# A change to a kernel

A Trainium2 kernel in Tile for eight cores. Each change is traced through the code before it is run; then its result is given, and at the end why.

## The inputs

From the reference program:

~~~python
D_MODEL = 1024
BATCH = 1
SEQ = 256
DEPTH = 2
MIX_WIDTH = D_MODEL
POOL_WIDTH = MIX_WIDTH // 2
POOL_WINDOWS = (2, 4, 8, 16)
N_POOL_GROUPS = len(POOL_WINDOWS)
POOL_GROUP = POOL_WIDTH // N_POOL_GROUPS
ATTN_WIDTH = MIX_WIDTH - POOL_WIDTH
HEAD_DIM = 64
N_HEADS = ATTN_WIDTH // HEAD_DIM
N_KV_HEADS = 2
GQA_GROUP = N_HEADS // N_KV_HEADS
WINDOW = 128
BLOCK = 128
Q_OFF = POOL_WIDTH
K_OFF = Q_OFF + N_HEADS * HEAD_DIM
V_OFF = K_OFF + N_KV_HEADS * HEAD_DIM
IN_WIDTH = V_OFF + N_KV_HEADS * HEAD_DIM
N_KEYS = 128
N_EXPERTS = N_KEYS * N_KEYS
PEER_HEADS = 8
PEER_TOPK = 16
D_KEY = 256
D_HALF = D_KEY // 2
PEER_CHUNK = 128
RMS_EPS = 1e-6
N_MOD = 6
kernel_name = "hybrid_pool_swa_peer_adaln_trunk"
_drawn_inputs = setup_float32
def setup_float32(seed: int = 0) -> dict:
    key = jax.random.key(0)
    ks = jax.random.split(key, 20)
    f32 = jnp.float32
    nrm = lambda k, shape, s: jax.random.normal(k, shape, f32) * s
    return {
        "x": nrm(ks[0], (BATCH, SEQ, D_MODEL), 1.0),
        "c": nrm(ks[1], (BATCH, D_MODEL), 1.0),
        "w_ada": nrm(ks[2], (DEPTH, D_MODEL, N_MOD * D_MODEL), 0.5 * D_MODEL ** -0.5),
        "b_ada": nrm(ks[3], (DEPTH, N_MOD * D_MODEL), 0.02),
        "norm1_g": 1.0 + nrm(ks[4], (DEPTH, D_MODEL), 0.05),
        "norm2_g": 1.0 + nrm(ks[5], (DEPTH, D_MODEL), 0.05),
        "w_in": nrm(ks[6], (DEPTH, D_MODEL, IN_WIDTH), D_MODEL ** -0.5),
        "pool_w": nrm(ks[7], (DEPTH, N_POOL_GROUPS, POOL_GROUP, POOL_GROUP), POOL_GROUP ** -0.5),
        "pool_scale": 1.0 + nrm(ks[8], (DEPTH, POOL_WIDTH), 0.1),
        "q_norm_g": 1.0 + nrm(ks[9], (DEPTH, HEAD_DIM), 0.05),
        "k_norm_g": 1.0 + nrm(ks[10], (DEPTH, HEAD_DIM), 0.05),
        "attn_sinks": nrm(ks[11], (DEPTH, N_HEADS), 0.5),
        "mix_norm_g": 1.0 + nrm(ks[12], (DEPTH, MIX_WIDTH), 0.05),
        "w_out": nrm(ks[13], (DEPTH, MIX_WIDTH, D_MODEL), MIX_WIDTH ** -0.5),
        "peer_wq": nrm(ks[14], (DEPTH, D_MODEL, PEER_HEADS * D_KEY), D_MODEL ** -0.5),
        "peer_subkeys": nrm(ks[15], (DEPTH, 2, N_KEYS, D_HALF), D_HALF ** -0.5),
        "peer_u": nrm(ks[16], (DEPTH, N_EXPERTS, D_MODEL), D_MODEL ** -0.5),
        "peer_v": nrm(ks[17], (DEPTH, N_EXPERTS, D_MODEL), PEER_HEADS ** -0.5),
    }
def setup_float32(seed=0):
    import zlib
    import numpy as np
    out = dict(_drawn_inputs(seed))
    spreads = {}
    factors = {'norm2_g': 3.08, 'q_norm_g': 5.081, 'k_norm_g': 5.027, 'attn_sinks': 8.0}
    for name, (base, spread) in spreads.items():
        noise = np.random.default_rng([zlib.crc32(name.encode()), seed]).standard_normal(out[name].shape)
        drawn = base * np.exp(spread * noise) if base else spread * noise
        out[name] = __import__('jax').numpy.asarray(drawn.astype(out[name].dtype))
    for name, factor in factors.items():
        out[name] = (out[name] * factor).astype(out[name].dtype)
    return out
def setup_inputs():
    return {k: jnp.asarray(v).astype(jnp.bfloat16) for k, v in setup_float32(0).items()}
~~~

## The kernel

This version passes the check below. Parts that the changes do not touch are left out, as marked.

~~~python
import numpy as np
from concourse import mybir
import concourse.bass as bass
AF = mybir.ActivationFunctionType
ALU = mybir.AluOpType
AX = mybir.AxisListType
BF = mybir.dt.bfloat16
F32 = mybir.dt.float32
F16 = mybir.dt.float16
U32 = mybir.dt.uint32
GROUP = [list(range(8))]
EPS = 1e-6
CORES = ("core_a", "core_b", "hbm")
WINDOWS = (2, 4, 8, 16)
NT = 16
def input_shard_spec():
    return {
        "w_ada": (None, None, CORES),
        "b_ada": (None, CORES),
        "peer_u": (None, CORES, None),
        "peer_v": (None, CORES, None),
    }
def bf16_np(a):
    import ml_dtypes
# ... lines 25 to 39 stand in the diff
        for hh in range(2):
            for q in range(128):
                h, t = q // NT, 128 * hh + NT * r + q % NT
                dist = t - key
# ... lines 44 to 59 stand in the diff
        nxt = []
        for g, n in live:
            done = False
            for _ in range(n):
                try:
                    next(g)
                except StopIteration:
                    done = True
                    break
            if not done:
                nxt.append((g, n))
        live = nxt
# ... lines 72 to 89 stand in the diff
        tc.psum_pool(name="psO", bufs=2) as psO,
    ):
# ... lines 92 to 143 stand in the diff
                big(w_in[l][:, i, :], ins["w_in"][l, 128 * i:128 * i + 128])
        def load_wout(l):
            pw[l] = wp.tile([128, 4, 128], BF, name="pw")
            big(pw[l][:], ins["pool_w"][l].rearrange("g c d -> c g d"))
            w_out[l] = wp.tile([128, 8, 1024], BF, name="w_out")
            for i in range(4):
                big(w_out[l][:, i, :], ins["w_out"][l, 128 * i:128 * i + 128])
            for g in range(2):
                for i in range(2):
                    big(w_out[l][g * 64:(g + 1) * 64, 4 + 2 * i:6 + 2 * i, :],
                        ins["w_out"][l, 512 + g * 256 + 128 * i:640 + g * 256 + 128 * i].rearrange("(h d) n -> d h n", d=64))
        def load_wq(l):
            subk[l] = wp.tile([128, 2, 128], BF, name="subk")
            big(subk[l][:], ins["peer_subkeys"][l].rearrange("p n d -> n p d"))
            wq[l] = wp.tile([128, 8, 2048], BF, name="wq")
            for i in range(8):
                for j in range(2):
                    big(wq[l][:, i, 1024 * j:1024 * j + 1024], ins["peer_wq"][l, 128 * i:128 * i + 128, 1024 * j:1024 * j + 1024])
        def load_v(l):
# ... lines 163 to 205 stand in the diff
        mixg = lambda l: sm[:, 40 + 8 * l:48 + 8 * l]
        psc = lambda l: sm[:, 56 + 4 * l:60 + 4 * l]
        qkg = cp.tile([128, 2], F32, name="qkg")
# ... lines 209 to 219 stand in the diff
                n = cc.remote_dma_broadcast_einops(dst_ap, src_ap, remote_sem=recv, **kw)
                cc.wait_inc(recv, n, acquire=[dst])
        GATHER = dict(repeat="R p f -> S p R f")
        A2A = dict(rearrange="R p S f -> S p R f")
        mod = {}
        def do_mod(l):
            pm = psG.tile([128, 512], F32, name="pg")
            for m in range(6):
                for k in range(8):
                    T_.matmul(pm[:, m:m + 1], wada[l][:, k, m * 128:(m + 1) * 128], cond[:, k:k + 1],
                              start=(k == 0), stop=(k == 7))
            mown = cp.tile([128, 6], F32, name=f"mown{l}")
            V_.tensor_add(mown[:], pm[:, 0:6], sm[:, 64 + 6 * l:70 + 6 * l])
            md = cp.tile([128, 8, 6], F32, name=f"mod{l}")
            exchange(md[:], md[:], mown[:], "mod", **GATHER)
            mf = md[:].rearrange("p r f -> p (r f)")
            A1 = cp.tile([128, 8], F32, name=f"A1_{l}")
            A2 = cp.tile([128, 8], F32, name=f"A2_{l}")
            V_.scalar_tensor_tensor(A1[:], mf[:, 8:16], 1.0, n1g(l), op0=ALU.add, op1=ALU.mult)
            V_.scalar_tensor_tensor(A2[:], mf[:, 32:40], 1.0, n2g(l), op0=ALU.add, op1=ALU.mult)
            mod[l] = dict(B1=mf[:, 0:8], A1=A1[:], g1=mf[:, 16:24], B2=mf[:, 24:32], A2=A2[:], g2=mf[:, 40:48])
            yield
        def bc(ap, n):
            return ap.unsqueeze(2).broadcast_to([128, ap.shape[1], n])
        H = [dict(), dict()]
        for hh in range(2):
            s = H[hh]
            s["qz"] = cp.tile([128, 2, 4, NT], F16, name=f"qz{hh}")
            s["sqz"] = cp.tile([128, 2, 4, NT], BF, name=f"sqz{hh}")
            P_.memset(s["qz"][:], 0.0)
            P_.memset(s["sqz"][:], 0.0)
        def new_hz(hh):
# ... lines 252 to 257 stand in the diff
        for k in range(2):
            S_.activation(xn[:, k, :], xall[:, k, :], AF.Square, accum_out=ssq[:, k:k + 1])
        rsqrt(rx[:], ssq[:], 1.0 / 1024, "x")
        for k in range(2):
            V_.tensor_scalar_mul(xn[:, k, :], xall[:, k, :], rx[:, k:k + 1])
        pt = psT.tile([128, 1024], BF, name="pt")
        for c in range(8):
            T_.transpose(pt[:, 32 * c:32 * c + 32], xown[:, 128 * c:128 * c + 128], ident[0:32, 0:32])
        for hh in range(2):
            xT = sp.tile([128, 8, NT], F32, name=f"xT{hh}")
            V_.tensor_copy(xT[:], pt[:, 0:256].rearrange("p (c h t) -> p c h t", h=2, t=NT)[:, :, hh, :])
            H[hh]["x"] = xT
        sinkr = cp.tile([128, 2], F32, name="sinkr")
        scs = {}
        for hh in range(2):
            scs[hh] = cp.tile([128, 257], F32, name=f"sc{hh}")
        def sinks_prep():
            pg = psG.tile([128, 512], F32, name="pg")
            T_.matmul(pg[:, 0:16], ones[0:1, :], sinks[:], start=True, stop=True)
            sinkp = cp.tile([128, 2, 8], F32, name="sinkp")
            V_.tensor_mul(sinkp[:], pg[:, 0:16].rearrange("p (a h) -> p a h", h=8),
                          hm[:, 0:8].unsqueeze(1).broadcast_to([128, 2, 8]))
            V_.reduce_sum(sinkr[:], sinkp[:], axis=AX.X)
        def h_first(hh):
            hz = new_hz(hh)
            pt = psT.tile([128, 1024], F16, name="pt")
            for c in range(8):
                T_.transpose(pt[:, 128 * c:128 * c + 128], xn[:, hh, c * 128:(c + 1) * 128], id16)
            for c in range(8):
                src = pt[:, 128 * c:128 * c + 128].rearrange("p (r t) -> p r t", t=NT)
                if c % 2 == 0:
                    V_.tensor_scalar(hz[:, 1:9, c, :], src, mod[0]["A1"][:, c:c + 1], mod[0]["B1"][:, c:c + 1],
                                     op0=ALU.mult, op1=ALU.add)
                else:
                    S_.activation(hz[:, 1:9, c, :], src, AF.Identity, bias=mod[0]["B1"][:, c:c + 1],
                                  scale=mod[0]["A1"][:, c:c + 1])
            yield
# ... lines 295 to 301 stand in the diff
            xa = sp.tile([128, 8, NT], F32, name=f"xa{hh}")
            V_.tensor_mul(xa[:], xt, bc(A, NT))
            r = sp.tile([128, NT], F32, name=f"rstd{hh}")
            rsqrt(r[:], p[:, 0:NT], 1.0 / 1024, hh)
            yield
            V_.tensor_mul(xa[:], xa[:], r[:].unsqueeze(1).broadcast_to([128, 8, NT]))
# ... lines 308 to 310 left out
        def M(l, hh):
            s, W = H[hh], w_in[l]
            hz = s["hz"]
            if hh == 0:
                P_.memset(hz[:, 0], 0.0)
                edge = sp.tile([128, 8, NT], F16, name="edge")
                V_.tensor_copy(edge[:], hz[:, 8])
                s["edge"] = edge
            else:
# ... lines 320 to 326 stand in the diff
            S_.activation(sqk[:], pk_[:, 0:128], AF.Square)
            yield
            for g in range(2):
                for hg in range(4):
                    o = 512 + 256 * g + 64 * hg
                    for c in range(8):
                        T_.matmul(pk_[64 * g:64 * g + 64, 256 + NT * hg:256 + NT * hg + NT], W[:, c, o:o + 64], hw[:, c, 1, :],
                                  start=(c == 0), stop=(c == 7))
                ss = slice(64 * g, 64 * g + 64)
                qsrc = pk_[ss, 256:320].rearrange("p (h t) -> p h t", h=4)
# ... lines 337 to 343 stand in the diff
            rsqrt(rr[:], pss[:, 0:3], 1.0 / 64, hh)
            for c in range(8):
                T_.matmul(pk_[:, 128:256], W[:, c, 1152:1280], hz[:, 1:9, c, :], start=(c == 0), stop=(c == 7))
            for g in range(4):
                for c in range(8):
                    T_.matmul(pk_[:, 320 + 32 * g:352 + 32 * g], W[:, c, 128 * g:128 * g + 128],
                              hw[:, c].rearrange("p s t -> p (s t)"), start=(c == 0), stop=(c == 7))
            yield
            rkb = sp.tile([128, 2, 64], F16, name=f"rkb{hh}")
            V_.tensor_copy(rkb[:], rr[:, 0:2].unsqueeze(2).broadcast_to([128, 2, 64]))
            kraw = sp.tile([128, 128], F16, name=f"kraw{hh}")
            S_.copy(kraw[:], pk_[:, 0:128])
            vT = sp.tile([128, 128], F16, name=f"vT{hh}")
            S_.copy(vT[:], pk_[:, 128:256])
            pT = sp.tile([128, 4, 32], F32, name="pT")
            S_.copy(pT[:].rearrange("p g t -> p (g t)"), pk_[:, 320:448])
            T_.matmul(pss[:, 128:256], rkb[:].rearrange("p g d -> p (g d)"), id16, start=True, stop=True)
            KT[hh] = sp.tile([128, 128], F16, name=f"KT{hh}")
            V_.tensor_mul(KT[hh][:], kraw[:], pss[:, 128:256])
            yield
            nk = 128 * (hh + 1)
            for kh in range(hh + 1):
                T_.matmul(pss[:, 256 + 128 * kh:384 + 128 * kh], s["qz"][:].rearrange("p g h t -> p (g h t)"), KT[kh][:],
                          start=True, stop=True)
            pt = psT.tile([128, 1024], F16, name="pt")
            T_.transpose(pt[:, 0:128], vT[:], id16)
            VT[hh] = sp.tile([128, 128], F16, name=f"VT{hh}")
            S_.copy(VT[hh][:], pt[:, 0:128])
            sc = scs[hh]
            V_.tensor_copy(sc[:, nk:nk + 1], sinkr[:, l:l + 1])
            V_.scalar_tensor_tensor(sc[:, 0:nk], pss[:, 256:256 + nk], rr[:, 2:3], bias[:, 128 * hh:128 * hh + nk],
                                    op0=ALU.mult, op1=ALU.add)
            nmx = sp.tile([128, 1], F32, name=f"nmx{hh}")
            V_.tensor_reduce(nmx[:], sc[:, 0:nk + 1], axis=AX.X, op=ALU.max, negate=True)
            yield
            pr = sp.tile([128, 257], F16, name=f"pr{hh}")
            den = sp.tile([128, 1], F32, name=f"den{hh}")
            S_.activation(pr[:, 0:nk + 1], sc[:, 0:nk + 1], AF.Exp, bias=nmx[:], accum_out=den[:])
            a2 = sp.tile([128, 4, 32], F32, name="a2")
            a4 = sp.tile([128, 4, 32], F32, name="a4")
            P_.tensor_add(a2[:, :, 1:32], pT[:, :, 1:32], pT[:, :, 0:31])
            P_.tensor_add(a4[:, 1:4, 3:32], a2[:, 1:4, 3:32], a2[:, 1:4, 1:30])
            P_.tensor_add(a2[:, 2:4, 7:32], a4[:, 2:4, 7:32], a4[:, 2:4, 3:28])
            P_.tensor_add(a4[:, 3, 16:32], a2[:, 3, 16:32], a2[:, 3, 8:24])
            P_.tensor_copy(a4[:, 0:3:2, 16:32], a2[:, 0:3:2, 16:32])
            P_.tensor_mul(a4[:, :, 16:32], a4[:, :, 16:32], inv[:, hh])
            pooled = sp.tile([128, 4, NT], F16, name=f"pooled{hh}")
            P_.tensor_sub(pooled[:], a4[:, :, 16:32], pT[:, :, 16:32])
            yield
            V_.reciprocal(den[:], den[:])
            V_.tensor_scalar_mul(pr[:, 0:nk], pr[:, 0:nk], den[:])
            pt = psT.tile([128, 1024], F16, name="pt")
            for kh in range(hh + 1):
                T_.transpose(pt[:, 128 * kh:128 * kh + 128], pr[:, 128 * kh:128 * kh + 128], id16)
            prT = sp.tile([128, 256], F16, name=f"prT{hh}")
# ... lines 399 to 405 stand in the diff
            for kh in range(hh + 1):
                T_.matmul(po[:, 0:128], VT[kh][:], prT[:, 128 * kh:128 * kh + 128], start=(kh == 0), stop=(kh == hh))
            for g in range(2):
                ss = slice(g * 64, g * 64 + 64)
                V_.tensor_copy(y[ss, 4:8, :], po[ss, g * 64:(g + 1) * 64].rearrange("p (h t) -> p h t", h=4))
            yield
            ysq = sp.tile([128, 8, NT], BF, name=f"ysq{hh}")
            S_.activation(ysq[:], y[:], AF.Square)
            for hf in range(2):
                for c in range(4):
                    T_.matmul(po[:, 256 + NT * hf:256 + NT * hf + NT], ones, ysq[:, 4 * hf + c, :], start=(c == 0), stop=(c == 3))
            V_.tensor_mul(y[:], y[:], bc(mixg(l), NT))
            yield
            ry = sp.tile([128, 2 * NT], F32, name=f"ry{hh}")
            rsqrt(ry[:], po[:, 256:256 + 2 * NT], 1.0 / 512, hh)
            yn = sp.tile([128, 8, NT], F16, name=f"yn{hh}")
# ... lines 422 to 428 stand in the diff
                              start=(k == 0), stop=(k == 7))
            x1 = sp.tile([128, 8, NT], F32, name=f"x1{hh}")
            V_.tensor_mul(x1[:], pm[:, 0:8 * NT].rearrange("p (c t) -> p c t", c=8), bc(mod[l]["g1"], NT))
            V_.tensor_add(x1[:], x1[:], s["x"][:])
            s["x1"] = x1
            yield
            h2 = sp.tile([128, 8, NT], F16, name=f"h2{hh}")
            yield from norm_mod(x1[:], mod[l]["A2"], mod[l]["B2"], h2[:], hh)
            s["h2"] = h2
            h2a = sp.tile([128, 8, 8, NT], F16, name=f"h2a{hh}", tag=f"hx{hh}")
            exchange(h2a[:], h2a[:].rearrange("p r c t -> p r (c t)"), h2[:].rearrange("p c t -> p (c t)"), f"q{hh}", **GATHER)
            s["h2a"] = h2a
        def subkeys(l):
            pt = psT.tile([128, 1024], BF, name="pt")
            for p in range(2):
                T_.transpose(pt[:, 128 * p:128 * p + 128], subk[l][:, p, :], ident)
            subT = sp.tile([128, 256], BF, name="subT")
            S_.copy(subT[:], pt[:, 0:256])
            subk[l] = subT
# ... lines 448 to 454 stand in the diff
                              start=(c == 0), stop=(c == 7))
                if j % 4 == 3:
                    yield
            qb = sp.tile([128, 2, 8, NT], F16, name=f"qb{hh}")
            S_.copy(qb[:].rearrange("p q h t -> p h q t"), pq[:, 0:256].rearrange("p (h q t) -> p h q t", q=2, t=NT))
            pS = psG.tile([128, 512], F32, name="pg")
            for p in range(2):
                T_.matmul(pS[:, 128 * p:128 * p + 128], qb[:, p].rearrange("p h t -> p (h t)"), subk[l][:, 128 * p:128 * p + 128],
                          start=True, stop=True)
            sS = sp.tile([128, 256], F32, name=f"sS{hh}")
            V_.tensor_copy(sS[:], pS[:, 0:256])
            s["sS"] = sS
            yield
        def R(l, hh):
# ... lines 469 to 473 left out
            for p in range(2):
                src, rep = sS[:, 128 * p:128 * p + 128], s2[:, 128 * p:128 * p + 128]
                V_.max(tv[:, p, 0:8], src)
                V_.max_index(ti[:, p, 0:8], tv[:, p, 0:8], src)
                yield
                V_.match_replace(rep, tv[:, p, 0:8], src, -1e30)
# ... lines 480 to 482 left out
            tif = sp.tile([128, 2, 16], F16, name="tif")
            S_.copy(tif[:], ti[:])
            cand = sp.tile([128, 256], F32, name="cand", tag="cand")
            V_.tensor_add(cand[:].rearrange("p (i j) -> p i j", i=16),
                          tv[:, 0, :].unsqueeze(2).broadcast_to([128, 16, 16]),
                          tv[:, 1, :].unsqueeze(1).broadcast_to([128, 16, 16]))
            yield
            bv = sp.tile([128, 16], F32, name="bv")
            bj = sp.tile([128, 16], U32, name="bj")
            c2 = sp.tile([128, 256], F32, name="c2", tag="s2")
            V_.max(bv[:, 0:8], cand[:])
            V_.match_replace(c2[:], bv[:, 0:8], cand[:], -1e30)
            yield
# ... lines 496 to 504 stand in the diff
            yield
            ku = sp.tile([128, 2, 16], U32, name="ku")
            V_.tensor_single_scalar(ku[:, 0, :], bj[:], 4, op=ALU.logical_shift_right)
            V_.tensor_single_scalar(ku[:, 1, :], bj[:], 15, op=ALU.bitwise_and)
            kf = sp.tile([128, 2, 16], F16, name="kf")
            V_.tensor_copy(kf[:], ku[:])
            yield
            L = sp.tile([128, 2, 16, 16], F16, name="L", tag="cand")
            for p in range(2):
                V_.tensor_tensor(L[:, p], kf[:, p, :].unsqueeze(1).broadcast_to([128, 16, 16]), iotaI, op=ALU.is_equal)
# ... lines 515 to 520 stand in the diff
            pkm = sp.tile([128, 3, 2, 16], F32, name="pkm")
            V_.tensor_mul(pkm[:], pk[:].unsqueeze(2).broadcast_to([128, 3, 2, 16]),
                          hm[:, 8:10].unsqueeze(1).unsqueeze(3).broadcast_to([128, 3, 2, 16]))
            pkt = sp.tile([128, 3, 2, 16], F32, name="pkt")
            V_.transpose(pkt[:].rearrange("p a x k -> p (a x k)"), pkm[:].rearrange("p a x k -> p (a x k)"))
            pkT = sp.tile([128, 3, NT], F16, name=f"pkT{hh}")
            V_.tensor_add(pkT[:], pkt[:, :, 0, :], pkt[:, :, 1, :])
# ... lines 528 to 535 stand in the diff
                V_.tensor_tensor(oh1[:], iotaB, tb(0), op=ALU.is_equal)
                yield
                V_.tensor_mul(oh1[:], oh1[:], tb(2))
                for bb in range(2):
                    pG = psO.tile([128, 512], F32, name="po")
                    for q in range(4):
                        t = 4 * bb + q
                        T_.matmul(pG[:, 128 * q:128 * q + 128], oh2[:, :, t], oh1[:, :, t], start=True, stop=True)
                    t0 = 8 * b + 4 * bb
                    S_.copy(Gs[:, :, t0:t0 + 4], pG[:].rearrange("p (q n) -> p n q", q=4))
                yield
            Gr = sp.tile([128, 8, 16, NT], F16, name=f"Gr{hh}")
# ... lines 548 to 551 left out
        def A(l, hh):
            s = H[hh]
            ge = sp.tile([128, 16, 128], F16, name=f"ge{hh}", tag=f"ge{hh}")
            for jj in range(4):
# ... lines 556 to 562 stand in the diff
            s["ge"] = ge
            yield
        def O(l, hh):
            s = H[hh]
            ge = s["ge"]
            for i in range(4):
                gv = ge[:, 4 * i:4 * i + 4, :].rearrange("p j (r t) -> p j r t", t=NT)
                V_.tensor_mul(gv, gv, s["Gr"][:, :, 4 * i:4 * i + 4, :].rearrange("p r j t -> p j r t"))
            oS = sp.tile([128, 8, 8, NT], F16, name="oS", tag="Gs")
            for cq in range(2):
                po = psO.tile([128, 512], F32, name="po")
                for q in range(4):
                    c = 4 * cq + q
                    for j in range(16):
                        T_.matmul(po[:, 128 * q:128 * q + 128], vw[l][:, j, 128 * c:128 * c + 128], ge[:, j, :],
                                  start=(j == 0), stop=(j == 15))
                    if q < 3:
                        yield
                dst = oS[:, :, 4 * cq:4 * cq + 4, :].rearrange("p s c t -> p c s t")
                src = po[:].rearrange("p (c s t) -> p c s t", c=4, t=NT)
                if cq == 0:
                    S_.copy(dst, src)
                else:
                    V_.tensor_copy(dst, src)
                yield
            oR = sp.tile([128, 8, 8, NT], F16, name=f"oR{hh}", tag=f"hx{hh}")
            exchange(oR[:], oR[:].rearrange("p r c t -> p r (c t)"), oS[:].rearrange("p s c t -> p s (c t)"), f"o{hh}", **A2A)
            s["oR"] = oR
            yield
        def N(l, hh):
            s = H[hh]
            oR = s["oR"]
            pf = psO.tile([128, 512], F32, name="po")
            for r in range(8):
                T_.matmul(pf[:, 0:128], id16, oR[:, r].rearrange("p c t -> p (c t)"), start=(r == 0), stop=(r == 7))
            x2 = sp.tile([128, 8, NT], F32, name=f"x2{hh}")
            V_.tensor_mul(x2[:], pf[:, 0:128].rearrange("p (c t) -> p c t", c=8), bc(mod[l]["g2"], NT))
            V_.tensor_add(x2[:], x2[:], s["x1"][:])
            s["x"] = x2
            yield
            if l == 0:
                hn = sp.tile([128, 8, NT], F16, name=f"hn{hh}")
                yield from norm_mod(x2[:], mod[1]["A1"], mod[1]["B1"], hn[:], hh)
                hz = new_hz(hh)
                exchange(hz[:, 1:9], hz[:, 1:9].rearrange("p r c t -> p r (c t)"), hn[:].rearrange("p c t -> p (c t)"),
                         f"h{hh}", **GATHER)
            else:
                xb = sp.tile([128, 8, NT], BF, name=f"xb{hh}")
                V_.tensor_copy(xb[:], x2[:])
                pt = psT.tile([128, 1024], BF, name="pt")
                for c in range(8):
                    T_.transpose(pt[0:NT, 128 * c:128 * c + 128], xb[:, c, :], ident)
                xo = sp.tile([NT, 1024], BF, name="xo", tag=f"xo{hh}")
                V_.tensor_copy(xo[:], pt[0:NT, :])
                s["xo"] = xo
                fin = wp.tile([NT, 8, 1024], BF, name=f"fin{hh}", tag=("w_in", "w_out")[hh])
# ... lines 619 to 649 stand in the diff
~~~

## The check

Each version is built for the chip and then run in the instruction-level simulator with its race detector on. The run must end, and the outputs must be finite and agree with the reference within bounds. A version can fail by a data race, a semaphore race, a deadlock, NaN or inf, wrong values, a read of memory that it has not written, or a refusal by the build. The simulator fills memory that was never written with NaN and refuses most reads of bytes that still belong to an earlier tile. Tile gives a tile its slot at its first write; tiles of one tag take their slots in the order in which the code first writes them, while other ready work may be reordered; a deadlock over slots is found when the kernel is built.

## Change 1, to the kernel above

~~~diff
--- before.py
+++ after.py
@@ -25,15 +25,15 @@
     return np.ascontiguousarray(a).astype(ml_dtypes.bfloat16)
 def tables():
     p = np.arange(128)
-    cst = np.zeros((128, 258), np.float32)
-    cst[:, 0:128] = np.eye(128)
-    cst[:, 128:256] = 1.0
-    cst[:, 256:258] = p[:, None] // 64 == np.arange(2)[None, :]
-    c16 = np.zeros((128, 128 + 256 + 1024), np.float32)
-    c16[:, 0:128] = np.eye(128)
-    c16[:, 128:384] = np.repeat(np.arange(16), 16)[None, :]
-    c16[:, 384:] = np.repeat(np.arange(128), 8)[None, :]
-    bias = np.zeros((8, 128, 384), np.float32)
+    a = np.zeros((128, 258), np.float32)
+    a[:, 0:128] = np.eye(128)
+    a[:, 128:256] = 1.0
+    a[:, 256:258] = p[:, None] // 64 == np.arange(2)[None, :]
+    b = np.zeros((8, 128, 1930), np.float32)
+    b[:, :, 0:256] = np.repeat(np.arange(16), 16)
+    b[:, :, 256:1280] = np.repeat(np.arange(128), 8)
+    b[:, :, 1664:1672] = p[:, None] // NT == np.arange(8)[None, :]
+    b[:, :, 1672:1674] = (p[:, None] // NT) % 2 == np.arange(2)[None, :]
     inv = np.zeros((8, 2, 4, NT), np.float32)
     key = np.arange(256)
     for r in range(8):
@@ -44,16 +44,16 @@
                 ok = (dist >= 0) & (dist < 128)
                 row = np.where(ok, -(2.0 ** -(h + 1)) * dist, -1e30)
                 if hh == 0:
-                    bias[r, q, 0:128] = row[0:128]
+                    b[r, q, 1280:1408] = row[0:128]
                 else:
-                    bias[r, q, 128:384] = row
+                    b[r, q, 1408:1664] = row
             for g, w in enumerate(WINDOWS):
                 for t in range(NT):
                     inv[r, hh, g, t] = 1.0 / min(128 * hh + NT * r + t + 1, w)
-    hm = np.zeros((128, 10), np.float32)
-    hm[:, 0:8] = p[:, None] // NT == np.arange(8)[None, :]
-    hm[:, 8:10] = (p[:, None] // NT) % 2 == np.arange(2)[None, :]
-    return cst, c16, bias.reshape(8 * 128, 384), inv.reshape(8, 128), hm
+    hi = bf16_np(inv).astype(np.float32)
+    b[:, :, 1674:1802] = hi.reshape(8, 1, 128)
+    b[:, :, 1802:1930] = (inv - hi).reshape(8, 1, 128)
+    return bf16_np(a), bf16_np(b.reshape(8 * 128, 1930))
 def run(*gens):
     live = [g if isinstance(g, tuple) else (g, 1) for g in gens]
     while live:
@@ -72,18 +72,14 @@
 def kernel(tc, ins, outs):
     nc = tc.nc
     out = outs[0]
-    cst_np, c16_np, bias_np, inv_np, hm_np = tables()
-    cst_d = nc.inline_tensor(bf16_np(cst_np), name="cst_tab")
-    c16_d = nc.inline_tensor(c16_np.astype(np.float16), name="c16_tab")
-    bias_d = nc.inline_tensor(bf16_np(bias_np), name="bias_tab")
-    inv_d = nc.inline_tensor(inv_np, name="inv_tab")
-    hm_d = nc.inline_tensor(hm_np, name="hm_tab")
+    a_np, b_np = tables()
+    a_d = nc.inline_tensor(a_np, name="a_tab")
+    b_d = nc.inline_tensor(b_np, name="b_tab")
     pid = nc.partition_id()
     with (
         tc.sbuf_pool(name="const", bufs=1) as cp,
         tc.sbuf_pool(name="wts", bufs=1) as wp,
         tc.sbuf_pool(name="work", bufs=1) as sp,
-        tc.sbuf_pool(name="stage", bufs=3) as up,
         tc.psum_pool(name="psT", bufs=2) as psT,
         tc.psum_pool(name="psA", bufs=2) as psA,
         tc.psum_pool(name="psG", bufs=2) as psG,
@@ -92,52 +88,44 @@
         V_, S_, P_, T_ = nc.vector, nc.scalar, nc.gpsimd, nc.tensor
         rows = cp.tile([80, 128], BF, name="rows")
         ld, ld2 = nc.sync.dma_start, nc.scalar.dma_start
+        epsc = cp.tile([128, 1], F32, name="epsc")
+        V_.memset(epsc[:], EPS)
+        warm = cp.tile([128, 1], F32, name="warm")
+        S_.preload_act_table_set("natural_log_exp_and_others")
         ld(rows[0:8, :], ins["c"][0].rearrange("(r f) -> r f", f=128))
+        cst = cp.tile([128, 258], BF, name="cst")
+        ld(cst[:], a_d[:])
         ld(rows[64:76, :], ins["b_ada"].rearrange("l (r f) -> (l r) f", f=128))
-        cst = cp.tile([128, 258], BF, name="cst")
-        ld2(cst[:], cst_d[:])
-        ld(rows[8:24, :], ins["norm1_g"].rearrange("l (r f) -> (l r) f", f=128))
+        ld2(rows[8:24, :], ins["norm1_g"].rearrange("l (r f) -> (l r) f", f=128))
         ld2(rows[24:40, :], ins["norm2_g"].rearrange("l (r f) -> (l r) f", f=128))
         for l in range(2):
-            ld(rows[40 + 8 * l:44 + 8 * l, :], ins["mix_norm_g"][l, 0:512].rearrange("(r f) -> r f", f=128))
+            ld2(rows[40 + 8 * l:44 + 8 * l, :], ins["mix_norm_g"][l, 0:512].rearrange("(r f) -> r f", f=128))
             ld2(
                 rows[44 + 8 * l:48 + 8 * l, :].rearrange("h (g d) -> h g d", g=2),
                 ins["mix_norm_g"][l, 512:1024].rearrange("(g h d) -> h g d", g=2, h=4),
             )
-        ld(rows[56:64, :], ins["pool_scale"].rearrange("l (r f) -> (l r) f", f=128))
-        for g in range(2):
-            ld2(rows[76:78, g * 64:(g + 1) * 64], ins["q_norm_g"][:, :])
-            ld(rows[78:80, g * 64:(g + 1) * 64], ins["k_norm_g"][:, :])
+        ld2(rows[56:64, :], ins["pool_scale"].rearrange("l (r f) -> (l r) f", f=128))
+        for k, nm in enumerate(("q_norm_g", "k_norm_g")):
+            ld2(rows[76 + 2 * k:78 + 2 * k, :].rearrange("l (g d) -> l g d", g=2),
+                ins[nm][:, :].unsqueeze(1).broadcast_to([2, 2, 64]))
         xall = sp.tile([128, 2, 1024], BF, name="xall", tag="Gs")
-        for k in range(2):
-            ld2(xall[:, k, :], ins["x"][0, 128 * k:128 * k + 128, :])
         xown = sp.tile([32, 1024], BF, name="xown", tag="s2")
-        for k in range(2):
-            ld2(xown[NT * k:NT * k + NT, :], ins["x"][0, bass.ds(pid * NT + 128 * k, NT), :])
-        c16 = cp.tile([128, 1408], F16, name="c16")
-        ld2(c16[:], c16_d[:])
-        bias = cp.tile([128, 384], BF, name="bias")
-        ld2(bias[:], bias_d[bass.ds(pid * 128, 128), :])
+        tab = cp.tile([128, 1930], BF, name="tab")
         sinks = cp.tile([1, 16], BF, name="sinks")
-        ld2(sinks[:], ins["attn_sinks"].rearrange("l h -> (l h)")[None, :])
-        hm = cp.tile([128, 10], F32, name="hm")
-        ld2(hm[:], hm_d[:])
-        inv = cp.tile([128, 2, 4, NT], F32, name="inv")
-        ld2(inv[:].rearrange("p a g t -> p (a g t)"), inv_d[bass.ds(pid, 1), :].broadcast_to([128, 128]))
         wada, w_in, w_out, wq, vw, subk, pw, uT = {}, {}, {}, {}, {}, {}, {}, {}
         ada = wp.tile([128, 2, 8, 768], BF, name="ada", tag="vw")
         recent = []
         def big(dst, src):
             d = ld(dst, src)
             recent.append(d.ins.name)
-            if len(recent) > 3:
-                tc.add_manual_dep(d.ins, recent[-4], mybir.DependencyInfo(
+            if len(recent) > 4:
+                tc.add_manual_dep(d.ins, recent[-5], mybir.DependencyInfo(
                     mybir.DependencyClass.Sync, mybir.DependencyReason.DATA), reason="few loads in flight")
         def load_ada(l):
             wada[l] = ada[:, l]
-            for i in range(4):
-                big(wada[l][:, 2 * i:2 * i + 2, :],
-                    ins["w_ada"][l, 256 * i:256 * i + 256].rearrange("(c p) n -> p c n", p=128))
+            for i in range(2):
+                (ld if l == 0 else big)(wada[l][:, 4 * i:4 * i + 4, :],
+                    ins["w_ada"][l, 512 * i:512 * i + 512].rearrange("(c p) n -> p c n", p=128))
         def load_win(l):
             w_in[l] = wp.tile([128, 8, 1280], BF, name="w_in")
             for i in range(8):
@@ -163,43 +151,53 @@
             vw[l] = wp.tile([128, 16, 1024], BF, name="vw", tag="vw")
             for i in range(16):
                 big(vw[l][:, i, :], ins["peer_v"][l, 128 * i:128 * i + 128])
+        def load_u(l):
+            uT[l] = wp.tile([128, 16, 1024], BF, name="uT")
+            for j in range(16):
+                big(uT[l][:, j, :], ins["peer_u"][l, 128 * j:128 * j + 128])
         def U(l):
-            uT[l] = wp.tile([128, 16, 8, 128], BF, name="uT")
             for j in range(16):
-                us = up.tile([128, 1024], BF, name="us")
-                big(us[:], ins["peer_u"][l, 128 * j:128 * j + 128])
                 pt = psT.tile([128, 1024], BF, name="pt")
                 for c in range(8):
-                    T_.transpose(pt[:, 128 * c:128 * c + 128], us[:, 128 * c:128 * c + 128], ident)
-                    if c == 3:
-                        yield
-                dst = uT[l][:, j].rearrange("p c e -> p (c e)")
+                    T_.transpose(pt[:, 128 * c:128 * c + 128], uT[l][:, j, 128 * c:128 * c + 128], ident)
                 if j % 4 == 0:
-                    V_.tensor_copy(dst, pt[:])
+                    V_.tensor_copy(uT[l][:, j, :], pt[:])
                 else:
-                    S_.copy(dst, pt[:])
+                    S_.copy(uT[l][:, j, :], pt[:])
                 yield
         ident = cst[:, 0:128]
         ones = cst[:, 128:256]
         blk2 = cst[:, 256:258]
-        id16 = c16[:, 0:128]
-        iotaI = c16[:, 128:384].rearrange("p (i k) -> p i k", k=16)
-        iotaB = c16[:, 384:1408].rearrange("p (n t) -> p n t", t=8)
+        iotaI = tab[:, 0:256].rearrange("p (i k) -> p i k", k=16)
+        iotaB = tab[:, 256:1280].rearrange("p (n t) -> p n t", t=8)
+        bias = tab[:, 1280:1664]
+        hm = tab[:, 1664:1674]
         load_ada(0)
+        ld(xall[:], ins["x"][0].rearrange("(k p) d -> p k d", p=128))
+        ld(xown[:].rearrange("(k t) d -> k t d", k=2),
+           ins["x"][0].rearrange("(k r t) d -> k r t d", k=2, t=NT)[:, bass.ds(pid, 1)].squeeze(1))
+        ld(tab[:], b_d[bass.ds(pid * 128, 128), :])
+        ld(sinks[:], ins["attn_sinks"].rearrange("l h -> (l h)")[None, :])
         load_win(0)
         load_wout(0)
         load_wq(0)
+        load_u(0)
         load_ada(1)
-        epsc = cp.tile([128, 1], F32, name="epsc")
-        V_.memset(epsc[:], EPS)
+        id16t = cp.tile([128, 128], F16, name="id16")
+        V_.tensor_copy(id16t[:], ident)
+        id16 = id16t[:]
+        inv = cp.tile([128, 2, 4, NT], F32, name="inv")
+        P_.tensor_add(inv[:].rearrange("p a g t -> p (a g t)"), tab[:, 1674:1802], tab[:, 1802:1930])
         sm = cp.tile([128, 80], F32, name="sm")
         pt = psT.tile([128, 1024], BF, name="pt")
         T_.transpose(pt[:, 0:80], rows[:, :], ident[0:80, 0:80])
         V_.tensor_copy(sm[:], pt[:, 0:80])
         cond = cp.tile([128, 8], F16, name="cond")
         ce = cp.tile([128, 8], F32, name="ce")
-        S_.activation(ce[:], sm[:, 0:8], AF.Tanh, scale=0.5)
-        V_.tensor_scalar(ce[:], ce[:], 0.5, 0.5, op0=ALU.mult, op1=ALU.add)
+        V_.tensor_scalar(ce[:], sm[:, 0:8], -1.0, 80.0, op0=ALU.mult, op1=ALU.min)
+        S_.activation(ce[:], ce[:], AF.Exp)
+        V_.tensor_scalar_add(ce[:], ce[:], 1.0)
+        V_.reciprocal(ce[:], ce[:])
         V_.tensor_mul(cond[:], ce[:], sm[:, 0:8])
         n1g = lambda l: sm[:, 8 + 8 * l:16 + 8 * l]
         n2g = lambda l: sm[:, 24 + 8 * l:32 + 8 * l]
@@ -209,11 +207,11 @@
         V_.scalar_tensor_tensor(qkg[:], sm[:, 76:78], 0.125, sm[:, 78:80], op0=ALU.mult, op1=ALU.mult)
         def rsqrt(dst, src, scale, key):
             n = 1
-            for s in dst.shape[1:]:
-                n *= s
+            for s_ in dst.shape[1:]:
+                n *= s_
             tmp = sp.tile([128, n], F32, name=f"rs{n}_{key}")
-            S_.activation(tmp[:], src, AF.Sqrt, bias=epsc[:], scale=scale)
-            V_.reciprocal(dst, tmp[:])
+            S_.activation(tmp[:], src, AF.Ln, bias=epsc[:], scale=scale)
+            S_.activation(dst, tmp[:], AF.Exp, scale=-0.5)
         def exchange(dst, dst_ap, src_ap, stream, **kw):
             with tc.collective(replica_groups=GROUP, shared_outs=[dst], sems=1, stream=stream) as cc:
                 (recv,) = cc.sems
@@ -252,6 +250,9 @@
             hz = sp.tile([128, 9, 8, NT], F16, name=f"hz{hh}", tag=f"hx{hh}")
             H[hh]["hz"] = hz
             return hz
+        def tables_for(name):
+            S_.preload_act_table_set(name)
+        E = mybir.EngineType
         ssq = cp.tile([128, 2], F32, name="ssq")
         rx = cp.tile([128, 2], F32, name="rx")
         xn = sp.tile([128, 2, 1024], F16, name="xn", tag="ge0")
@@ -295,7 +296,7 @@
         def norm_mod(xt, A, B, h, hh):
             sq = sp.tile([128, 8, NT], BF, name=f"sq{hh}")
             S_.activation(sq[:], xt, AF.Square)
-            p = psG.tile([128, 512], F32, name="pg")
+            p = (psG, psA)[hh].tile([128, 512], F32, name=("pg", "pa")[hh])
             for c in range(8):
                 T_.matmul(p[:, 0:NT], ones, sq[:, c, :], start=(c == 0), stop=(c == 7))
             yield
@@ -320,7 +321,7 @@
                 V_.tensor_copy(hz[:, 0], H[0]["edge"][:])
             hw = sp.tile([128, 8, 2, NT], F16, name=f"hw{hh}")
             V_.tensor_copy(hw[:], hz[:, bass.ds(pid, 2), :, :].rearrange("p s c t -> p c s t"))
-            pk_ = psG.tile([128, 512], F32, name="pg")
+            pk_ = (psG, psA)[hh].tile([128, 512], F32, name=("pg", "pa")[hh])
             for c in range(8):
                 T_.matmul(pk_[:, 0:128], W[:, c, 1024:1152], hz[:, 1:9, c, :], start=(c == 0), stop=(c == 7))
             sqk = sp.tile([128, 128], BF, name=f"sqk{hh}")
@@ -337,7 +338,7 @@
                 S_.activation(s["sqz"][ss, g], qsrc, AF.Square)
                 V_.tensor_scalar_mul(s["qz"][ss, g], qsrc, qkg[ss, l:l + 1])
                 yield
-            pss = psG.tile([128, 512], F32, name="pg")
+            pss = (psG, psA)[hh].tile([128, 512], F32, name=("pg", "pa")[hh])
             T_.matmul(pss[:, 0:2], sqk[:], blk2, start=True, stop=True)
             T_.matmul(pss[:, 2:3], s["sqz"][:].rearrange("p g h t -> p (g h t)"), ones[:, 0:1], start=True, stop=True)
             rr = sp.tile([128, 3], F32, name=f"rr{hh}")
@@ -399,7 +400,7 @@
             V_.tensor_copy(prT[:, 0:nk], pt[:, 0:nk])
             yield
             y = sp.tile([128, 8, NT], F32, name=f"y{hh}")
-            po = psG.tile([128, 512], F32, name="pg")
+            po = (psG, psA)[hh].tile([128, 512], F32, name=("pg", "pa")[hh])
             for g in range(4):
                 T_.matmul(po[:, 128 + NT * g:128 + NT * g + NT], pw[l][:, g, :], pooled[:, g, :], start=True, stop=True)
             V_.tensor_mul(y[:, 0:4, :], po[:, 128:192].rearrange("p (g t) -> p g t", g=4), bc(psc(l), NT))
@@ -422,7 +423,7 @@
             V_.tensor_mul(yn[:].rearrange("p (a c) t -> p a c t", a=2), y[:].rearrange("p (a c) t -> p a c t", a=2),
                           ry[:].rearrange("p (a t) -> p a t", a=2).unsqueeze(2).broadcast_to([128, 2, 4, NT]))
             yield
-            pm = psG.tile([128, 512], F32, name="pg")
+            pm = (psG, psA)[hh].tile([128, 512], F32, name=("pg", "pa")[hh])
             for c in range(8):
                 for k in range(8):
                     T_.matmul(pm[:, NT * c:NT * c + NT], w_out[l][:, k, c * 128:c * 128 + 128], yn[:, k, :],
@@ -448,7 +449,7 @@
             yield
         def Q(l, hh):
             s = H[hh]
-            pq = psA.tile([128, 512], F32, name="pa")
+            pq = psG.tile([128, 512], F32, name="pg")
             for j in range(16):
                 for c in range(8):
                     T_.matmul(pq[:, NT * j:NT * j + NT], wq[l][:, c, 128 * j:128 * j + 128], s["h2"][:, c, :],
@@ -496,9 +497,10 @@
             V_.max(bv[:, 8:16], c2[:])
             nb = sp.tile([128, 1], F32, name="nb")
             gs = sp.tile([128, 1], F32, name="gs")
-            V_.tensor_scalar_mul(nb[:], bv[:, 0:1], -1.0)
+            V_.tensor_scalar_mul(nb[:], bv[:, 0:1], -0.5)
             pk = sp.tile([128, 3, 16], F32, name="pk")
-            S_.activation(pk[:, 2, :], bv[:], AF.Exp, bias=nb[:], accum_out=gs[:])
+            th = sp.tile([128, 2, 16], F32, name="th")
+            S_.activation(th[:, 0, :], bv[:], AF.Tanh, bias=nb[:], scale=0.5)
             yield
             V_.max_index(bj[:, 0:8], bv[:, 0:8], cand[:])
             V_.max_index(bj[:, 8:16], bv[:, 8:16], c2[:])
@@ -515,6 +517,10 @@
                 V_.tensor_mul(L[:, p], L[:, p], tif[:, p, :].unsqueeze(2).broadcast_to([128, 16, 16]))
                 yield
             V_.reduce_sum(pk[:, 0:2, :], L[:].rearrange("p q i k -> p q k i"), axis=AX.X)
+            V_.tensor_scalar(th[:, 1, :], th[:, 0, :], -1.0, 1.0, op0=ALU.mult, op1=ALU.add)
+            V_.reciprocal(th[:, 1, :], th[:, 1, :])
+            V_.scalar_tensor_tensor(pk[:, 2, :], th[:, 0, :], 1.0, th[:, 1, :], op0=ALU.add, op1=ALU.mult)
+            V_.reduce_sum(gs[:], pk[:, 2, :], axis=AX.X)
             V_.reciprocal(gs[:], gs[:])
             V_.tensor_scalar_mul(pk[:, 2, :], pk[:, 2, :], gs[:])
             yield
@@ -528,8 +534,8 @@
             yield
             Gs = sp.tile([128, 128, NT], F16, name="Gs", tag="Gs")
             for b in range(2):
-                oh1 = sp.tile([128, 128, 8], F16, name="oh1")
-                oh2 = sp.tile([128, 128, 8], F16, name="oh2")
+                oh1 = sp.tile([128, 128, 8], F16, name="oh1", bufs=2)
+                oh2 = sp.tile([128, 128, 8], F16, name="oh2", bufs=2)
                 tb = lambda a: pkT[:, a, 8 * b:8 * b + 8].unsqueeze(1).broadcast_to([128, 128, 8])
                 V_.tensor_tensor(oh2[:], iotaB, tb(1), op=ALU.is_equal)
                 yield
@@ -556,7 +562,7 @@
                 pa = psA.tile([128, 512], F32, name="pa")
                 for q in range(4):
                     for c in range(8):
-                        T_.matmul(pa[:, 128 * q:128 * q + 128], uT[l][:, 4 * jj + q, c, :], s["h2a"][:, :, c, :],
+                        T_.matmul(pa[:, 128 * q:128 * q + 128], uT[l][:, 4 * jj + q, 128 * c:128 * c + 128], s["h2a"][:, :, c, :],
                                   start=(c == 0), stop=(c == 7))
                     yield
                 S_.activation(ge[:, 4 * jj:4 * jj + 4, :].rearrange("p j t -> p (j t)"), pa[:], AF.Gelu)
@@ -619,31 +625,41 @@
                 exchange(fin[:], fin[:], xo[:], f"h{hh}", **GATHER)
                 ld(out[0, 128 * hh:128 * hh + 128].rearrange("(r p) d -> p r d", p=NT), fin[:])
             yield
-        run(do_mod(0))
-        run(h_first(0))
-        sinks_prep()
-        run(M(0, 0))
-        run(subkeys(0))
-        run(h_first(1))
-        run(Q(0, 0))
-        run(do_mod(1))
-        run((R(0, 0), 2), M(0, 1), U(0))
-        load_v(0)
-        load_win(1)
-        load_wout(1)
-        run(Q(0, 1))
-        load_wq(1)
-        run((R(0, 1), 1), chain(A(0, 0), O(0, 0), A(0, 1)))
-        run(N(0, 0), O(0, 1))
-        load_v(1)
-        run(M(1, 0))
-        run(subkeys(1))
-        run(Q(1, 0), N(0, 1))
-        run((R(1, 0), 2), M(1, 1), U(1))
-        run(Q(1, 1))
-        run((R(1, 1), 1), chain(A(1, 0), O(1, 0), A(1, 1)))
-        run(N(1, 0), O(1, 1))
-        run(N(1, 1))
+        LNEXP, GELU = "natural_log_exp_and_others", "gelu_and_others"
+        with tc.manual_schedule(engines={E.PE, E.Activation, E.DVE}):
+            run(do_mod(0))
+            sinks_prep()
+            run(h_first(0))
+            run(h_first(1))
+            run(M(0, 0), M(0, 1))
+            tables_for(GELU)
+            run(subkeys(0))
+            run(Q(0, 0))
+            run(R(0, 0), chain(Q(0, 1), U(0)))
+            run(do_mod(1))
+            load_v(0)
+            load_win(1)
+            load_wout(1)
+            load_wq(1)
+            run((R(0, 1), 1), (chain(A(0, 0), A(0, 1)), 2))
+            load_u(1)
+            tables_for(LNEXP)
+            run(O(0, 0))
+            run(O(0, 1), late(N(0, 0), 5))
+            load_v(1)
+            run(M(1, 0), late(N(0, 1), 3))
+            run(subkeys(1))
+            run(Q(1, 0), M(1, 1))
+            tables_for(GELU)
+            run(R(1, 0), chain(Q(1, 1), U(1)))
+            run((R(1, 1), 1), (chain(A(1, 0), A(1, 1)), 2))
+            run(O(1, 0))
+            run(O(1, 1), late(N(1, 0), 5))
+            run(N(1, 1))
+def late(gen, n):
+    for _ in range(n):
+        yield
+    yield from gen
 def chain(*gens):
     for g in gens:
         yield from g
~~~

### Trace

1. Hunks in order.
 - `tables()` packs everything into `a` (128×258) and `b` (8×128×1930), both bf16.
 - Kernel head: two inline tensors, and the `stage` pool is gone.
 - Loads: `rows`, `xall`, `xown`, `tab` and `ada` loads are merged or moved, and `big` allows four in flight.
 - `load_u` fills `uT` raw, and `U` transposes it in place.
 - `id16`, `inv`, `hm`, `bias` and the iotas get new sources.
 - SiLU goes through Exp, and `rsqrt` through Ln and Exp.
 - PSUM: `M` and `norm_mod` use psG for hh 0 and psA for hh 1; `Q` moves to psG.
 - `R`: softmax goes through Tanh; `oh1`/`oh2` get two slots.
 - The driver is reordered under `manual_schedule` for PE, Activation and DVE, with `late` added.

2. Does the bf16 packing lose values? The iotas reach 127, which is exact in 8 significand bits. `bias` is a power of two times dist below 128, or -1e30, and was bf16 before. `hm` is 0 or 1. `inv` is split into `hi` and `inv - hi`, and `P_.tensor_add(inv..., tab[:, 1674:1802], tab[:, 1802:1930])` restores it to about 2^-17. Columns: 256+1024=1280; bias 1280..1664; hm 1664..1674; then 128 and 128 give 1930. The slices agree, and all rows for one pid come from `b_d[bass.ds(pid * 128, 128), :]`.

3. Are all 80 rows of `rows` written? 0–8 c, 8–40 norms, 40–56 mix for both l, 56–64 scale, 64–76 b_ada, 76–78 q, 78–80 k. The q and k loads broadcast a source to [2,2,64]; the destination keeps l as its partition dim and splits only columns. Complete.

4. `ld(xown[:].rearrange("(k t) d -> k t d", k=2), ...)`: the destination has k stepping 16 partitions and t stepping one. The Trainium skill's DMA rules warn that a non-leading SBUF dim stepping partitions is mis-addressed, since the partition comes from dim 0 only. Kept literally, only partitions 0 and 16 would be reached, and rows 1–15 and 17–31 would stay unwritten before `T_.transpose(... xown ...)`. However, 16·row×2 followed by row×16 is one regular run of 32 partitions, so the destination alone folds to [32,1024]; the source k and t do not fold. The printed lines do not show whether the builder folds it. In flat reading the data is right: source rows 128k+16·pid+t land at partition 16k+t. This stays open as a risk.

5. `uT`: load j puts expert rows on partitions. `U` transposes the eight 128-column blocks into `pt`, then copies them over `uT[l][:, j, :]`. Block c then holds d on partitions and experts on columns, which is the lhsT that `A` reads at `128 * c:128 * c + 128`. The copy waits for all eight transposes because it reads `pt`. For j=0, 8 and 15 the shape is [128,1024] bf16, 2 KiB, one bank.

6. SiLU: min(-x,80), exp, plus 1, reciprocal, times x. Finite and right. `rsqrt`: exp(-0.5·ln(scale·s+eps)) is right, and `epsc` is set by the early memset. Its Ln and Exp have the natural_log_exp set; the skill lists both functions in it.

7. Softmax: th=tanh((bv-bv0)/2) with `nb` at -0.5·bv0; (1+th)/(1-th)=exp(bv-bv0). The denominator lies in [1,2]. Cancellation near th=-1 costs only a small absolute amount. `gs` is then summed on DVE from `pk[:, 2, :]`, written one instruction earlier; Tile makes that dependency. For values: the top entry gives 1.

8. PSUM: pools T, A, G, O are two banks each, eight in all. In `run(M(0, 0), M(0, 1))` each generator has its own pool. There pk_ and pss are open together; po comes after the last pk_ read (`S_.copy(pT...)`) and takes its bank; pm follows pss. `Q` holds pq, then pS, in psG; beside M(1,1) in psA they do not meet. In `run(O(0, 1), late(N(0, 0), 5))` O's first po closes in round 4; round 6 opens pf beside O's second po. Two slots suffice.

9. Could `pT`, `a2`, `a4`, one slot each, deadlock the interleaved M? ACT meets the second `S_.copy(pT...)` before the first M has traced its Pool reads of pT. Those Pool reads need only pT(0), a2, a4 and `inv`, and write `pooled0`; none waits on a later PE, ACT or DVE instruction. Pool is not in the manual set, so they can be scheduled while ACT's head waits. The a2(1) writes then follow the release of a2(0). No cycle.

10. Other shared names: M(0,1) reads `H[0]["edge"]`, KT[0] and VT[0], each written by M(0,0), which goes first in every round. `hx0` runs hz, h2a, oR, hz: A(0,0) finishes before O(0,0) writes oR, and N reads it before the new hz. `Gs` runs xall, Gs, Gs, oS, oS in traced order.

11. Loads: `load_v(0)` comes after do_mod(1), the last reader of `ada` in tag vw. `load_win(1)` and `load_wout(1)` follow both layer-0 M; `load_wq(1)` follows Q(0,1); `load_u(1)` follows A(0,1); `load_v(1)` follows O(0,1). Each fifth-back dependency points to an earlier load, whose slot depends on earlier traced work. U(1) waits for load_u(1), itself free after A. No ring appears.

12. Activation tables: Tanh and Gelu run after `tables_for(GELU)`, N of layer 0 and M of layer 1 after LNEXP, R(1) after GELU again. N with l=1 uses no rsqrt. Whether the gelu set holds Tanh the Trainium skill does not say; it does say that the back end places a needed load.

13. Space: c16 2816, bias 768, hm 40 and stage 6144 bytes go; tab 3860, id16 256, th 128 and oh slots 4096 come. The total falls.

14. Operands: Pool touches only SBUF. DVE takes bf16 `hm` with one PSUM input in `sinks_prep`, which is within the one-PSUM-input rule. `warm` is never accessed.

15. Weighing: arithmetic, slots and ordering close. The riskiest new access is the xown load of step 4, held up only by its destination being one regular run of 32 partitions; if the simulator takes dim 0 alone, the transpose would meet unwritten rows. The next risk is manual order over pT, closed by the free Pool reads in step 9. The forecast is a pass, with real doubt left on xown.

Verdict before the run: it passes the check (chance of passing: 66 in 100).

### Result

The version read memory that it had not written, or went out of bounds.

~~~text
concourse.bass_interp.WorkerFailure: Worker process crashed during simulation: 1 (exit code 1), 2 (exit code 1), 3 (exit code 1), 4 (exit code 1), 5 (exit code 1), 6 (exit code 1), 7 (exit code 1), 8 (exit code 1)
Worker 1 raised ValueError: xown_141: access pattern [[16384, 2], [1, 16384]] at element offset 0, with 2-byte elements, spans bytes [0, 32768) of each partition, counted from the tensor's first byte there, but the tensor's bytes there are [0, 2048). On trn2 a run past the end does not wrap into the next partition: it lands on whatever is allocated after the tensor in the same one. Keep the access inside the tensor, or allocate one tensor that covers the whole range
(The other workers' errors are in this exception's `raised`, and on stderr.)
~~~

## Trying a fix

Step 4 of the trace found this. In worker 1's `xown_141` pattern, 16384 is its 16 partitions times 1024, and the trailing 16384 elements are the 32768 bytes set against a row of 2048. Each half needs its own destination with partitions in dim 0.

~~~diff
--- before.py
+++ after.py
@@ -175,6 +175,6 @@
         load_ada(0)
         ld(xall[:], ins["x"][0].rearrange("(k p) d -> p k d", p=128))
-        ld(xown[:].rearrange("(k t) d -> k t d", k=2),
-           ins["x"][0].rearrange("(k r t) d -> k r t d", k=2, t=NT)[:, bass.ds(pid, 1)].squeeze(1))
+        for k in range(2):
+            ld(xown[NT * k:NT * k + NT, :], ins["x"][0, bass.ds(pid * NT + 128 * k, NT), :])
         ld(tab[:], b_d[bass.ds(pid * 128, 128), :])
         ld(sinks[:], ins["attn_sinks"].rearrange("l h -> (l h)")[None, :])
~~~

Each load now names 16 consecutive partitions of 1024 elements, so no pattern leaves its 2048-byte row, and the two loads fill all 32 rows before the transposes. Slots and bytes stay the same, with one more DMA on the queue. The other printed loads keep partitions in dim 0 alone. The doubt left is a race or a wrong value later in the run, which the early stop could have hidden. Chance of passing: 80 in 100.

The patched version passed the check.

The pass confirms that two loads, each with 16 partitions in dim 0, cure the fault; the patched version was not run on a chip. The patch adds no wait. It gives up only the merging of the two `xown` loads into one DMA and leaves the rest of the change in place. Its hunk is the only one, so the run tested it alone. The printed code shows no other load that needs the same mending.

## Why change 1 failed

The rule that decides the case is on the Trainium skill's DMA page: the partition of an SBUF operand comes from dim 0 only, and later steps run on inside that partition. Before the change, `xown[NT * k:NT * k + NT, :]` gave each load one half, with its rows in dim 0.

On a chip the result would be wrong too: the page says that such a pattern builds, runs and lands in unrelated SBUF bytes, measured on trn2. Here 30 rows of `xown` would also miss their data; the chip case was not run.

The trace in hindsight. Step 4 reached the right line and the right rule, even the partitions 0 and 16 and the rows left unwritten, then let a possible fold outweigh it: "the destination alone folds to [32,1024]". It assumed that a builder might merge k with t. The printed message speaks against that. Its pattern `[[16384, 2], [1, 16384]]` keeps k in a dim of its own, stepping 16384 elements. The fold that does happen is t with d, and it leaves the span as it was. The skill's rule, applied to the destination as written, gave the failure before the run.

Step 4 also expected unwritten rows before the transpose; the access itself is refused first. Step 15 then kept a pass at 66, although the only support for this line was an unseen fold.

The pass of the patched version bears out the outcome that step 15 expected of the other parts of the change.

To carry over. When several SBUF loads are merged into one DMA, write out the SBUF side's pattern as given: only dim 0 may step partitions, and the remaining dims must fit in one partition's bytes of the tile. Do not count on a fold of dim 0 with a later dim that steps partitions.
